# A change to a kernel

A Trainium2 kernel in raw Bass. Each change is traced through the code before it is run; then its result is given, and at the end why.

## The inputs

From the reference program:

~~~python
D_MODEL = 1024
BATCH = 1
SEQ = 1024
DEPTH = 1
HEAD_DIM = 64
N_HEADS = D_MODEL // HEAD_DIM
N_HEADS_SB = N_HEADS // 2
N_HEADS_DIL = N_HEADS - N_HEADS_SB
D_SB = N_HEADS_SB * HEAD_DIM
D_DIL = N_HEADS_DIL * HEAD_DIM
D_IN = 3 * D_SB + 3 * D_DIL
D_FF = 2816
DILATED_PATTERNS = ((128, 1), (512, 4), (2048, 16))
BLOCK = 128
ROPE_THETA = 10000.0
RMS_EPS = 1e-6
HALF_STEP = 0.5
kernel_name = 'hybrid_stickbreak_dilated_macaron'
_drawn_inputs = setup_inputs
def setup_inputs(seed: int = 0) -> dict:
    key = jax.random.key(seed)
    ks = jax.random.split(key, 16)
    def normal(k, shape, scale):
        return jax.random.normal(k, shape, jnp.float32) * scale
    def gain(k, shape):
        return 1.0 + 0.02 * jax.random.normal(k, shape, jnp.float32)
    dm, df = D_MODEL ** -0.5, D_FF ** -0.5
    return {
        'x': normal(ks[0], (BATCH, SEQ, D_MODEL), 1.0),
        'ffn1_norm': gain(ks[1], (DEPTH, D_MODEL)),
        'ffn1_w_gate': normal(ks[2], (DEPTH, D_MODEL, D_FF), dm),
        'ffn1_w_up': normal(ks[3], (DEPTH, D_MODEL, D_FF), dm),
        'ffn1_w_down': normal(ks[4], (DEPTH, D_FF, D_MODEL), df),
        'mix_norm': gain(ks[5], (DEPTH, D_MODEL)),
        'w_in': normal(ks[6], (DEPTH, D_MODEL, D_IN), dm),
        'sb_out_norm': gain(ks[7], (DEPTH, D_SB)),
        'dil_out_norm': gain(ks[8], (DEPTH, D_DIL)),
        'w_out': normal(ks[9], (DEPTH, D_MODEL, D_MODEL), dm),
        'ffn2_norm': gain(ks[10], (DEPTH, D_MODEL)),
        'ffn2_w_gate': normal(ks[11], (DEPTH, D_MODEL, D_FF), dm),
        'ffn2_w_up': normal(ks[12], (DEPTH, D_MODEL, D_FF), dm),
        'ffn2_w_down': normal(ks[13], (DEPTH, D_FF, D_MODEL), df),
        'final_norm': gain(ks[14], (D_MODEL,)),
    }
def setup_inputs(seed=0):
    import zlib
    import numpy as np
    out = dict(_drawn_inputs(seed))
    spreads = {}
    factors = {'ffn1_norm': 5.052,
     'sb_out_norm': 5.703,
     'dil_out_norm': 5.956,
     'ffn2_norm': 8.0,
     'final_norm': 2.873}
    for name, (base, spread) in spreads.items():
        noise = np.random.default_rng([zlib.crc32(name.encode()), seed]).standard_normal(out[name].shape)
        drawn = base * np.exp(spread * noise) if base else spread * noise
        out[name] = jnp.asarray(drawn.astype(out[name].dtype))
    for name, factor in factors.items():
        out[name] = (out[name] * factor).astype(out[name].dtype)
    return out
~~~

## The kernel

This version passes the check below. Parts that the changes do not touch are left out, as marked.

~~~python
from contextlib import ExitStack
import numpy as np
import concourse.bass as bass
from concourse import mybir
F32 = mybir.dt.float32
F32R = mybir.dt.float32r
ALU = mybir.AluOpType
ACT = mybir.ActivationFunctionType
P = 128
SEQ = 1024
D = 1024
DFF = 2816
HEAD = 64
HALF = 512
TT = SEQ // P
KT = D // P
CH = 2
PAIRS = 4
GROUP = D // 2
EPS = 1e-6
SCALE = HEAD ** -0.5
NEG = -1e30
class Norm:
    def __init__(self, sem, tag, b, gain, xn_hi, xn_lo):
        self.b, self.gain, self.xn_hi, self.xn_lo = b, gain, xn_hi, xn_lo
        self.square_root = sem(f"{tag}_sum_of_squares_and_root")
        self.rstd = sem(f"{tag}_rstd")
# ... lines 28 to 54 left out
        b, half, f = self.b, r // 2, 4 * (r % 2)
# ... lines 56 to 65 left out
        half, f = r // 2, 4 * (r % 2)
# ... lines 67 to 71 left out
        half, f = r // 2, 4 * (r % 2)
# ... lines 73 to 81 left out
NP = DFF // (2 * P)
# ... lines 83 to 86 left out
RING = 8
# ... lines 88 to 93 left out
DOWN = ((H11, "w00", 0, True, (0, 0)), (H21, "w10", 4, True, (0, 0)), (HS2, T2_AT, 0, False, (0, 1)),
# ... lines 95 to 99 left out
def ffn_block(nc, b, sem, tag, weights, norm, next_norm, t, scratch, x_src, store, load_x=False, next_weights=None,
              final_gain=None):
# ... lines 102 to 105 left out
        raw = (b.w_raw, t.up_raw)
# ... lines 107 to 142 left out
        w_sum, w_hi_done, w_split = sem(f"{tag}_w_sum"), sem(f"{tag}_w_hi_done"), sem(f"{tag}_w_split")
# ... lines 144 to 150 left out
        y_added = sem(f"{tag}_y_added")
        stored = sem(f"{tag}_stored")
# ... lines 153 to 156 left out
        block = ctx.enter_context(nc.Block())
# ... lines 158 to 629 left out
STEPS = 8
SB_KIND, DIL_KIND = 0, 1
HALVES = 6
Q, K, V = 0, 1, 2
PRODUCTS = ((Q, 0), (K, 0), (Q, 1), (K, 1), (V, 0), (V, 1))
ROTATED = 4
ROTATE_BEHIND = 1
UNITS = ((3, 2), (3, 2), (3, 3, 2), (3, 3, 2), (3, 3, 2, 0), (3, 3, 2, 0), (2, 2, 1, 0, 0), (0, 0, 1, 0, 0))
ENDS = {next(s for s in range(STEPS) if sum(map(sum, UNITS[:s + 1])) >= KT * (j + 1)): j for j in range(HALVES)}
# ... lines 639 to 644 left out
def bank_count(s):
    return sum(banks_of(u) for u in range(s))
BANKS = bank_count(STEPS)
# ... lines 648 to 665 left out
def v_turned_in(it, kind, s, project):
    if s == 0:
        return it, kind, 1
    if s == STEPS - 1 and project:
        return it + (kind + 1) // 2, (kind + 1) % 2, 0
    return None
# ... lines 672 to 697 stand in the diff
        w_loaded = [sem(f"w_loaded{i}") for i in range(2)]
        w_hi_done, w_split = sem("w_hi_done"), sem("w_split")
        proj_ready, proj_free = sem("proj_ready"), sem("proj_free")
        sb_hi_done, sb_split = sem("sb_qk_hi_done"), sem("sb_qk_split")
        rot_swapped = [sem(f"rot_swapped{i}") for i in range(2)]
        rot_cos, rot_sin, rot_sum = (sem(f"rot_{n}") for n in ("cos", "sin", "sum"))
        rot_hi_done, rot_split = sem("rot_hi_done"), sem("rot_split")
        z_ready = sem("z_ready")
        gates_ready, products_ready, sb_weights = sem("gates_ready"), sem("products_ready"), sem("sb_weights")
        dil_max, dil_negmax, dil_exp, dil_inv, dil_weights = (
# ... lines 708 to 718 stand in the diff
        values = b.ps[:, BANK_PV, :].rearrange("p (a n c) -> p a n c", a=2, n=2)
        def n_keys(s):
# ... lines 721 to 727 left out
        def pair_of(it, kind, ahead):
            k = kind + ahead
# ... lines 730 to 735 stand in the diff
                n = 3 * kind + piece
                slot = n % 2
                first = address(sp, (6 * it + n) * P)
# ... lines 739 to 747 stand in the diff
                    for part in range(2):
                        src = head * HEAD + part * 32
                        dst = head * HEAD + (1 - part) * 32
                        sp.dma_start(rot_swap[j % 2][dst:dst + 32, :], qk_raw[j % 2][src:src + 32, :]
                                     ).then_inc(rot_swapped[j % 2], 16)
            def store_part(it, kind, part):
                cols = slice(part * HALF, (part + 1) * HALF)
                sp.wait_ge(o_copied, 1 + STEPS * run(it, kind) + 4 * part + 4)
                for head in range(2):
                    first = address(sp, kind * GROUP + it * P + head * HEAD)
                    sp.dma_start(o_dram[bass.ds(first, HEAD), cols], o_stage[:, head, cols]
                                 ).then_inc(o_stored[part], 16)
            def one_run(it, kind, project=True, more=True):
                it1, kind1 = pair_of(it, kind, 1)
                it2, kind2 = pair_of(it, kind, 2)
                if project:
                    load_weights(it1, kind1, V)
                if kind1 == DIL_KIND:
                    swap_halves(it1, kind1, 0)
                    swap_halves(it1, kind1, 1)
                if more:
                    load_weights(it2, kind2, Q)
# ... lines 770 to 787 stand in the diff
            sp.sem_inc(w_loaded[1], 16)
            load_weights(0, 0, V)
            sp.wait_ge(b.x_stored, 16 * TT)
# ... lines 791 to 795 left out
            sp.sem_inc(o_stored[0], 32)
            sp.sem_inc(o_stored[1], 32)
            with sp.Fori(0, PAIRS - 1) as it:
# ... lines 799 to 807 stand in the diff
                for a in range(2):
                    nk = n_keys(s)
                    beta = weight[s % 2][a][:, SEQ - nk:SEQ]
                    pool.wait_ge(products_ready, 2 * STEPS * it + 2 * s + a + 1)
                    pool.tensor_tensor(beta, beta, stay[s % 2][a][:, SEQ - nk + 1:SEQ + 1], ALU.mult
                                       ).then_inc(sb_weights, 1)
            def split_weights(it, kind, piece):
                n = 3 * kind + piece
                slot = n % 2
# ... lines 817 to 819 left out
            def rotate_cos(it, j):
# ... lines 821 to 824 left out
                pool.tensor_tensor(rot_out[:, :], qk_raw[j % 2][:, :], cos_sb[:, half * HALF:(half + 1) * HALF],
                                   ALU.mult).then_inc(rot_cos, 1)
            def projected_lo(it, j):
                piece, half = PRODUCTS[j]
                cols = slice(half * HALF, (half + 1) * HALF)
# ... lines 830 to 866 stand in the diff
                if j == 2:
# ... lines 868 to 872 left out
            with pool.Fori(0, PAIRS - 1) as it:
# ... lines 874 to 880 stand in the diff
                n = 3 * kind + piece
                slot = n % 2
                act.wait_ge(w_loaded[slot], 16 * (3 * it + n // 2 + 1))
# ... lines 884 to 922 left out
            def projected(it, kind, j, bank=BANK_PROJ):
                piece, half = PRODUCTS[j]
                cols = slice(half * HALF, (half + 1) * HALF)
# ... lines 926 to 928 left out
                else:
                    if kind == DIL_KIND:
                        act.wait_ge(rot_split, 1 + ROTATED * it + j - (j > 0))
                    if kind == SB_KIND and (j > 1 or not (isinstance(it, int) and it == 0)):
                        act.wait_ge(sb_split, ROTATED * it + j - (j > 0))
                    act.activation(qk_raw[j % 2][:, :], b.ps[:, bank, :], ACT.Copy).then_inc(proj_free, 1)
                if piece != V and kind == SB_KIND:
                    act.wait_ge(proj_free, 1 + HALVES * run(it, kind) + j + 1)
                    act.activation(qk_hi[kind][piece][:, cols], qk_raw[j % 2][:, :], ACT.Copy).then_inc(sb_hi_done, 1)
# ... lines 938 to 946 stand in the diff
                act.activation(qk_hi[DIL_KIND][piece][:, half * HALF:(half + 1) * HALF], rot_out[:, :],
                               ACT.Copy).then_inc(rot_hi_done, 1)
            def values_low(it, kind, s):
                act.wait_ge(pv_ready, 4 + BANKS * run(it, kind) + bank_count(s + 1))
                act.activation(o_low[:, :, :], values[HEAD:P, :, 0, :], ACT.Copy
                               ).then_inc(o_low_done, 1)
            def step(it, kind, s, project=True, last=False):
                it1, kind1 = pair_of(it, kind, 1)
                nit, nkind, ns = (it, kind, s + 1) if s < STEPS - 1 else (it1, kind1, 0)
                ahead = not (last and s == STEPS - 1)
                leads = nkind == SB_KIND
                if ahead and leads:
                    elementwise(nit, nkind, ns, 0)
                if v_turned_in(it, kind, s, project):
                    i = turn_index(s, -1, True)
                    v_hi_part(*v_turned_in(it, kind, s, project), 1 + TURNS * run(it, kind) + i, BANK_TURN + i % 2)
                for j in range(banks_of(s)):
                    if project and ends_before(s, j):
                        projected(it1, kind1, ENDS[s])
                    weights_hi(it, kind, s, j, project)
                    if values_done(it, kind, s, j):
                        values_low(*values_done(it, kind, s, j))
                    if ahead and not leads and j == 0:
# ... lines 970 to 975 stand in the diff
                    projected(it1, kind1, ENDS[s])
                if project and s == 0:
                    split_weights(it1, kind1, K)
                if project and ENDS.get(s) == 2:
# ... lines 980 to 989 stand in the diff
            norm.hi_part(act, 2, 0)
            for j in range(HALVES):
# ... lines 992 to 1010 left out
        def _(dve):
# ... lines 1012 to 1086 left out
            def step(it, kind, s, project=True, last=False):
                it1, kind1 = pair_of(it, kind, 1)
                nit, nkind, ns = (it, kind, s + 1) if s < STEPS - 1 else (it1, kind1, 0)
                ahead = not (last and s == STEPS - 1)
                rot = None
                if project and kind1 == DIL_KIND and ENDS.get(s - 1, HALVES) < ROTATED:
                    rot = (it1, ENDS[s - 1])
                leads = nkind == DIL_KIND
                if ahead and leads:
                    elementwise(nit, nkind, ns, 0)
                if v_turned_in(it, kind, s, project):
                    i = turn_index(s, -1, True)
                    v_lo_part(*v_turned_in(it, kind, s, project), 1 + TURNS * run(it, kind) + i, BANK_TURN + i % 2)
                for j in range(banks_of(s)):
                    weights_lo(it, kind, s, j, project)
                    if values_done(it, kind, s, j):
                        values_out(*values_done(it, kind, s, j))
                    if ahead and not leads and j == 0:
                        elementwise(nit, nkind, ns, 0)
                    if ahead and j == (0 if leads else min(1, banks_of(s) - 1)):
# ... lines 1107 to 1119 stand in the diff
            norm.lo_part(dve, 2, 0)
            for j in range(HALVES):
                if j == 0:
# ... lines 1123 to 1128 stand in the diff
                for a in range(2):
                    ones = dve.memset(stay[s][a][:, SEQ:SEQ + 1], 1.0)
            ones.then_inc(tables_ready, 1)
# ... lines 1132 to 1141 left out
        def _(pe):
# ... lines 1143 to 1220 left out
            def values_behind(it, kind, s, j, n):
                bank = banks_back(it, kind, s, j, n)
                if bank:
                    it0, kind0, s0, _ = bank
                    weighted_values(*bank, not (isinstance(it0, int) and it0 == PAIRS - 1 and kind0 == DIL_KIND))
            def step(it, kind, s, proj=True, last=False):
                it1, kind1 = pair_of(it, kind, 1)
                nit, nkind, ns = (it, kind, s + 1) if s < STEPS - 1 else (it1, kind1, 0)
                if not (last and s == STEPS - 1):
                    scores(nit, nkind, ns)
                if v_turned_in(it, kind, s, proj):
                    i = turn_index(s, -1, True)
                    turn_v(*v_turned_in(it, kind, s, proj), BANK_TURN + i % 2, 1 + TURNS * run(it, kind) + i - 1)
# ... lines 1234 to 1246 stand in the diff
            pe.sem_inc(proj_free, 1)
            pe.sem_inc(proj_ready, 1)
            pe.sem_inc(pv_ready, 4)
            pe.sem_inc(o_copied, 1)
            pe.sem_inc(rot_split, 1)
# ... lines 1252 to 1270 left out
def stage_free(it, kind, s):
    v_turn = not (isinstance(it, int) and it == PAIRS - 1 and kind == DIL_KIND)
    if s < 2:
        n = turn_index(s + STEPS - 2, banks_of(s + STEPS - 2) - 1, True) + 1 - TURNS
    else:
        n = turn_index(s - 2, banks_of(s - 2) - 1, v_turn) + 1
# ... lines 1277 to 1436 stand in the diff
    def __init__(self, sb, work=None):
        self.work = sb("work", [P, TT * D]) if work is None else work
        self.xr_hi, self.xr_lo = (sb(f"x_operands_{n}", [P, 3, 4, HALF], F32R) for n in ("hi", "lo"))
        self.wr_hi, self.wr_lo = (sb(f"w_ring_{n}", [P, 4, HALF], F32R) for n in ("hi", "lo"))
# ... lines 1441 to 1443 left out
def constants():
    half = HEAD // 2
    inv_freq = np.float32(10000.0) ** (-np.arange(half, dtype=np.float32) / np.float32(half))
    ang = (np.arange(SEQ, dtype=np.float32)[None, :] * inv_freq[:, None]).astype(np.float32).astype(np.float64)
    cos, sin = np.cos(ang).astype(np.float32), np.sin(ang).astype(np.float32)
# ... lines 1449 to 1453 left out
    mask = np.stack([neg[row], neg[row + HEAD], ident[row], ident[row + HEAD]], axis=1)
# ... lines 1455 to 1458 left out
    log_count = np.where(count > 0, np.log(np.maximum(count, 1.0)) / SCALE, NEG).astype(np.float32)
    return {"ident_c": ident, "mask_c": mask, "log_count_c": log_count, "cos_c": cos_rows, "sin_c": sin_rows}
def build(nc, a, out):
    x_dram = nc.dram_tensor("x_between", [SEQ, D], F32, kind="Internal").ap()
    o_dram = nc.dram_tensor("o_between", [D, SEQ], F32, kind="Internal").ap()
    with ExitStack() as ctx:
        def sem(name):
            return ctx.enter_context(nc.semaphore(name))
        def sb(name, shape, dt=F32):
            return ctx.enter_context(nc.sbuf_tensor(name, shape, dt))
        b = Buffers()
        b.ps = ctx.enter_context(nc.psum_tensor("banks", [P, 8, HALF], F32))
        b.ident = sb("ident_sb", [P, P])
        gains = sb("gains_sb", [P, 4, KT])
        b.eps, b.sumsq, b.root, b.rstd = sb("eps", [P, 1]), sb("sumsq", [P, TT]), sb("root", [P, TT]), sb("rstd", [P, TT])
        b.scaled = sb("scaled_rows", [P, 4, D])
        b.w_raw = sb("w_raw", [P, CH, KT, P])
        b.w_hi = [sb(f"w_hi{t}", [P, KT, P], F32R) for t in range(CH)]
        b.w_lo = [sb(f"w_lo{t}", [P, KT, P], F32R) for t in range(CH)]
        b.first_pair = [sb(f"first_{n}", [P, KT, SEQ], F32R) for n in ("hi", "lo")]
# ... lines 1479 to 1482 left out
        mix_norm = Norm(sem, "mix_norm", b, gains[:, 1, :], *b.first_pair)
        ffn2_norm = Norm(sem, "ffn2_norm", b, gains[:, 3, :], None, None)
        final_norm = Norm(sem, "final_norm", b, None, None, None)
        scratch = (nc.dram_tensor("h_operands", [NP, P, 7, HALF], F32, kind="Internal").ap(),
                   nc.dram_tensor("down_operands", [NP, P, 2, 2, HALF], F32, kind="Internal").ap())
        with ExitStack() as first:
# ... lines 1489 to 1504 stand in the diff
    import concourse.bacc as bacc
    from concourse.bass_utils import run_bass_kernel_spmd as run
# ... lines 1507 to 1515 left out
        "mix_norm": feature_tiles(i["mix_norm"]),
# ... lines 1517 to 1533 left out
~~~

## The check

Each version is built for the chip and then run in the instruction-level simulator with its race detector on. The run must end, and the outputs must be finite and agree with the reference within bounds. A version can fail by a data race, a semaphore race, a deadlock, NaN or inf, wrong values, a read of memory that it has not written, or a refusal by the build. The simulator fills memory that was never written with NaN and refuses most reads of bytes that still belong to an earlier tile.

## Change 1, to the kernel above

~~~diff
--- before.py
+++ after.py
@@ -672,26 +672,51 @@
 def units_between(s, j):
     start = sum(map(sum, UNITS[:s])) + sum(UNITS[s][:j])
     return start, start + UNITS[s][j]
-def heads_block(nc, b, sem, norm, w_in, mask, log_count, cos, sin, o_dram, w_out, group_gain):
+OUT_TILES = 4
+OUT_SUMS = ((0, 1, 2), (3, 4), (5, 6), (7,))
+SUMS_IN_SLOT = {9: 0, 18: 1}
+SUMS_BEHIND = {15: 2, 19: 3}
+FIRST_SLOT = 10
+IN_SLOTS = BANKS - FIRST_SLOT
+TILE_IN_SLOT = {3: 0, 4: 1, 6: 2, 8: 3, 14: 4, 18: 5}
+PRODUCTS_OUT = 4 * TT
+def slot_of(s, j):
+    return bank_count(s) + j
+def heads_block(nc, outer, b, sem, norm, w_in, mask, log_count, cos, sin, o_dram, w_out, group_gain, x_dram):
     with ExitStack() as ctx:
         def sb(name, shape, dt=F32):
             return ctx.enter_context(nc.sbuf_tensor(f"heads_{name}", shape, dt))
-        cos_sb, sin_sb = sb("cos", [P, SEQ]), sb("sin", [P, SEQ])
+        with ExitStack() as early:
+            def until_last_run(name, shape, dt=F32):
+                return early.enter_context(nc.sbuf_tensor(f"heads_{name}", shape, dt))
+            stay = [[until_last_run(f"stay{s}{a}", [P, SEQ + 1]) for a in range(2)] for s in range(2)]
+            cos_sb, sin_sb = until_last_run("cos", [P, SEQ]), until_last_run("sin", [P, SEQ])
+            mask_f, mask_r = until_last_run("mask_f", [P, 4, P]), until_last_run("mask_r", [P, 4, P], F32R)
+            rot_swap = [until_last_run(f"rot_swap{i}", [P, HALF]) for i in range(2)]
+            qk_raw = [until_last_run(f"qk_raw{i}", [P, HALF]) for i in range(2)]
+            rot_out = until_last_run("rot_out", [P, HALF])
+            v_turned = until_last_run("v_feature_major", [P, HALF])
+            sb_hi = [until_last_run(f"{n}_hi0", [P, SEQ], F32R) for n in "qk"]
+            sb_lo = [until_last_run(f"{n}_lo0", [P, SEQ], F32R) for n in "qk"]
+            sb_v = until_last_run("v_both0", [P, TT, 2, P], F32R)
+        b.x_second = outer.enter_context(nc.sbuf_tensor("x_second", [P, TT * D], F32))
+        b.x = b.x_second[:, :].rearrange("p (t d) -> p t d", d=D)
+        o_raw, o_sq = [sb(f"o_raw{i}", [P, KT, P]) for i in range(2)], sb("o_sq", [P, 2, KT // 2, P])
+        o_hi = [sb(f"o_hi{i}", [P, KT, P], F32R) for i in range(2)] + b.w_hi
+        o_lo = [sb(f"o_lo{i}", [P, KT, P], F32R) for i in range(2)] + b.w_lo
+        o_fold = sb("o_fold", [P, OUT_TILES, 2, P])
+        sb("pad", [P, 64])
+        unit = sb("ones", [P, 1])
+        root, rstd = sb("root", [P, 2 * TT]), sb("rstd", [P, 2 * TT])
         log_count_sb = sb("log_count", [P, SEQ])
-        mask_f = sb("mask_f", [P, 4, P])
         wt = sb("wt", [P, 4, 4, 2, P], F32R)
         o_stage = sb("o_stage", [HEAD, 2, SEQ])
         w_raw, w_hi, w_lo = [b.w_raw[:, i, :, :] for i in range(2)], b.w_hi, b.w_lo
-        qk_hi = [[sb(f"{n}_hi{kind}", [P, SEQ], F32R) for n in "qk"] for kind in range(2)]
-        qk_lo = [[sb(f"{n}_lo{kind}", [P, SEQ], F32R) for n in "qk"] for kind in range(2)]
-        v_both = [sb(f"v_both{kind}", [P, TT, 2, P], F32R) for kind in range(2)]
+        qk_hi = [sb_hi, [sb(f"{n}_hi1", [P, SEQ], F32R) for n in "qk"]]
+        qk_lo = [sb_lo, [sb(f"{n}_lo1", [P, SEQ], F32R) for n in "qk"]]
+        v_both = [sb_v, sb("v_both1", [P, TT, 2, P], F32R)]
         o_low = sb("o_low", [HEAD, 2, P])
-        v_turned = sb("v_feature_major", [P, HALF])
         weight = [[b.scaled[:, 2 * s + a, :] for a in range(2)] for s in range(2)]
-        stay = [[sb(f"stay{s}{a}", [P, SEQ + 1]) for a in range(2)] for s in range(2)]
-        qk_raw = [sb(f"qk_raw{i}", [P, HALF]) for i in range(2)]
-        rot_swap, rot_out = [sb(f"rot_swap{i}", [P, HALF]) for i in range(2)], sb("rot_out", [P, HALF])
-        mask_r = sb("mask_r", [P, 4, P], F32R)
         row_max, neg_max, row_sum, row_inv = (sb(n, [P, 4]) for n in ("row_max", "neg_max", "row_sum", "row_inv"))
         tables_loaded = sem("tables_loaded")
         tables_ready = sem("tables_ready")
@@ -708,11 +733,17 @@
             sem(f"dil_{n}") for n in ("max", "negmax", "exp", "inv", "weights"))
         scores_seen = sem("dil_scores_seen")
         turned, turn_hi_done, turn_split = sem("turned"), sem("turn_hi_done"), sem("turn_split")
-        out_w_loaded = [sem(f"out_w_loaded{i}") for i in range(2)]
+        out_w_loaded = [sem(f"out_w_loaded{i}") for i in range(KT // 2)]
         out_w_hi_done, out_w_gained, out_w_split = (sem(f"out_w_{n}") for n in ("hi_done", "gained", "split"))
         pv_ready, o_low_done, o_low_sum, o_copied = (
             sem("pv_ready"), sem("o_low_done"), sem("o_low_sum"), sem("o_copied"))
         o_stored = [sem(f"o_stored{h}") for h in range(2)]
+        o_loaded = [sem(f"out_o_loaded{i}") for i in range(2)]
+        x_loaded = [sem(f"out_x_loaded{t}") for t in range(TT // 2)]
+        o_hi_done, o_split, o_squared = sem("out_o_hi_done"), sem("out_o_split"), sem("out_o_squared")
+        o_halved, o_folded, x_stored = sem("out_o_halved"), sem("out_o_folded"), sem("out_x_stored")
+        ones_set, sums_ready, root_done, rstd_done = (sem(f"out_{n}") for n in ("ones", "sums", "root", "rstd"))
+        y_ready, y_added = sem("out_y_ready"), sem("out_y_added")
         block = ctx.enter_context(nc.Block())
         BANK_PV, BANK_TURN, BANK_PROJ = 4, 5, 7
         z_banks = [b.ps[:, 2 * a:2 * a + 2, :].rearrange("p a c -> p (a c)") for a in range(2)]
@@ -730,6 +761,16 @@
             return it + k // 2, k % 2
         def run(it, kind):
             return 2 * it + kind
+        BANK_OUT, BANK_SUM = 7, 3
+        def out_bank(m):
+            return BANK_OUT if m < IN_SLOTS else m % 3
+        def sums_bank(i):
+            return BANK_OUT if i == 0 else BANK_SUM
+        def sums_columns(i):
+            first = 2 * OUT_SUMS[i][0]
+            return slice(first, first + 2 * len(OUT_SUMS[i]))
+        def out_w_raw(f):
+            return (b.w_raw[:, f, :, :].rearrange("p k c -> p (k c)") if f < 2 else b.x[:, f, :])
         @block.sync
         def _(sp):
             def load_weights(it, kind, piece):
@@ -739,9 +780,30 @@
                 sp.wait_ge(w_split, 2 + 6 * it + n - 1)
                 sp.dma_start(w_raw[slot][:, :, :], w_in[bass.ds(first, P), :].rearrange(
                     "p (k c) -> p k c", k=KT)).then_inc(w_loaded[slot], 16)
-            def load_out_weights(f):
-                sp.dma_start(b.w_raw[:, f % 2, :, :], w_out[f * P:(f + 1) * P, :].rearrange(
-                    "p (k c) -> p k c", k=KT)).then_inc(out_w_loaded[f % 2], 16)
+            def load_out_weights(i):
+                to = b.w_raw[:, :, :, :].rearrange("p t k c -> p t (k c)") if i == 0 else b.x[:, 2 * i:2 * i + 2, :]
+                sp.dma_start(to, w_out[2 * i * P:2 * (i + 1) * P, :].rearrange("(t p) d -> p t d", p=P)
+                             ).then_inc(out_w_loaded[i], 16)
+            def load_x(pair):
+                sp.dma_start(b.x[:, 2 * pair:2 * pair + 2, :], x_dram[2 * pair * P:2 * (pair + 1) * P, :].rearrange(
+                    "(t p) d -> p t d", p=P)).then_inc(x_loaded[pair], 16)
+            def load_o(t):
+                if t >= 2:
+                    sp.wait_ge(o_split, t - 1)
+                    sp.wait_ge(o_squared, t - 1)
+                sp.dma_start(o_raw[t % 2][:, 0:KT - 1, :], o_dram[0:D - P, t * P:(t + 1) * P].rearrange(
+                    "(f p) c -> p f c", p=P)).then_inc(o_loaded[t % 2], 16)
+            def last_features(t):
+                if t >= 2:
+                    sp.wait_ge(o_split, t - 1)
+                    sp.wait_ge(o_squared, t - 1)
+                sp.wait_ge(o_copied, 1 + STEPS * run(PAIRS - 1, DIL_KIND) + t + 1)
+                for head in range(2):
+                    sp.dma_start(o_raw[t % 2][head * HEAD:(head + 1) * HEAD, KT - 1, :],
+                                 o_stage[:, head, t * P:(t + 1) * P]).then_inc(o_loaded[t % 2], 16)
+            def store_x(t):
+                sp.wait_ge(y_added, 4 * t + 4)
+                sp.dma_start(x_dram[t * P:(t + 1) * P, :], b.x[:, t, :]).then_inc(x_stored, 16)
             def swap_halves(it, kind, j):
                 sp.wait_ge(proj_free, 1 + HALVES * run(it, kind) + j + 1)
                 for head in range(2):
@@ -770,18 +832,44 @@
                 if kind1 == DIL_KIND:
                     swap_halves(it1, kind1, 2)
                     swap_halves(it1, kind1, 3)
-                if not project:
-                    for f in range(2, KT):
-                        sp.wait_ge(out_w_split, f - 1)
-                        load_out_weights(f)
                 store_part(it, kind, 0)
                 if more:
                     load_weights(it2, kind2, K)
-                elif project:
-                    sp.wait_ge(w_split, 2 + 6 * PAIRS)
-                    load_out_weights(0)
-                    load_out_weights(1)
-                store_part(it, kind, 1)
+                    store_part(it, kind, 1)
+            def last_run():
+                sp.wait_ge(w_split, 2 + 6 * PAIRS)
+                load_out_weights(0)
+                sp.wait_ge(sb_weights, 2 * STEPS * PAIRS)
+                sp.wait_ge(rot_split, 1 + ROTATED * PAIRS)
+                for i in range(1, KT // 2):
+                    load_out_weights(i)
+                load_x(0)
+                store_part(PAIRS - 1, SB_KIND, 1)
+                sp.wait_ge(pv_ready, 4 + BANKS * run(PAIRS - 1, DIL_KIND))
+                for part in range(2):
+                    sp.wait_ge(o_stored[part], 32 * 2 * PAIRS)
+                load_o(0)
+                load_o(1)
+                last_features(0)
+                last_features(1)
+                for t in range(2, 4):
+                    load_o(t)
+                    last_features(t)
+                load_o(4)
+                sp.wait_ge(out_w_split, KT)
+                for pair in range(1, TT // 2):
+                    load_x(pair)
+                load_o(5)
+                last_features(4)
+                last_features(5)
+                store_x(0)
+                load_o(6)
+                last_features(6)
+                store_x(1)
+                load_o(7)
+                last_features(7)
+                for t in range(2, TT):
+                    store_x(t)
             sp.sem_inc(w_split, 4)
             sp.sem_inc(w_hi_done, 2)
             sp.sem_inc(w_loaded[0], 16)
@@ -799,9 +887,8 @@
                 one_run(it, SB_KIND)
                 one_run(it, DIL_KIND)
             one_run(PAIRS - 1, SB_KIND, more=False)
-            one_run(PAIRS - 1, DIL_KIND, project=False, more=False)
-            for h in range(2):
-                sp.wait_ge(o_stored[h], 32 * (2 * PAIRS + 1))
+            last_run()
+            b.x_stored = x_stored
         @block.gpsimd
         def _(pool):
             def products(it, s):
@@ -830,37 +917,56 @@
                 pool.wait_ge(sb_hi_done, ROTATED * it + j + 1)
                 pool.tensor_tensor(qk_lo[SB_KIND][piece][:, cols], qk_raw[j % 2][:, :],
                                    qk_hi[SB_KIND][piece][:, cols].bitcast(F32), ALU.subtract).then_inc(sb_split, 1)
-            def step(it, kind, s, project=True, last=False):
+            def step(it, kind, s):
                 it1, kind1 = pair_of(it, kind, 1)
                 if s < STEPS - 1:
                     if kind == SB_KIND:
                         products(it, s + 1)
-                elif not last and kind1 == SB_KIND:
+                elif kind1 == SB_KIND:
                     products(it1, 0)
-                if project and ENDS.get(s, HALVES) < ROTATED:
+                if ENDS.get(s, HALVES) < ROTATED:
                     if kind1 == DIL_KIND:
                         rotate_cos(it1, ENDS[s])
                     else:
                         projected_lo(it1, ENDS[s])
-                if project and s == 0:
+                if s == 0:
                     split_weights(it1, kind1, K)
-                if project and ENDS.get(s) == 2:
+                if ENDS.get(s) == 2:
                     split_weights(it1, kind1, V)
-                if more_after(it, project) and ENDS.get(s) == 3:
+                if more_after(it, True) and ENDS.get(s) == 3:
                     split_weights(*pair_of(it, kind, 2), Q)
             def split_out_weights(f):
-                raw = b.w_raw[:, f % 2, :, :].rearrange("p k c -> p (k c)")
+                raw = out_w_raw(f)
                 pool.wait_ge(out_w_hi_done, f + 1)
                 pool.tensor_tensor(raw, raw, group_gain[:, f:f + 1].to_broadcast([P, D]), ALU.mult
                                    ).then_inc(out_w_gained, 1)
-                pool.wait_ge(out_w_gained, f + 1)
+                pool.wait_ge(out_w_gained, f // 2 + 1)
                 pool.tensor_tensor(norm.xn_lo[:, f, :], raw, norm.xn_hi[:, f, :].bitcast(F32), ALU.subtract
                                    ).then_inc(out_w_split, 1)
-            def one_run(it, kind, project=True, last=False):
+            def result_tile(t):
+                pool.wait_ge(o_hi_done, t + 1)
+                pool.tensor_tensor(o_lo[t % OUT_TILES][:, :, :], o_raw[t % 2][:, :, :],
+                                   o_hi[t % OUT_TILES][:, :, :].bitcast(F32), ALU.subtract).then_inc(o_split, 1)
+                pool.wait_ge(o_squared, t + 1)
+                pool.tensor_tensor(o_sq[:, :, 0:2, :], o_sq[:, :, 0:2, :], o_sq[:, :, 2:4, :], ALU.add
+                                   ).then_inc(o_halved, 1)
+                pool.wait_ge(o_halved, t + 1)
+                if t >= OUT_TILES:
+                    pool.wait_ge(sums_ready, 1 if t < 7 else 2)
+                pool.tensor_tensor(o_fold[:, t % OUT_TILES, :, :], o_sq[:, :, 0, :], o_sq[:, :, 1, :], ALU.add
+                                   ).then_inc(o_folded, 1)
+            def one_run(it, kind):
                 for s in range(STEPS):
-                    step(it, kind, s, project, last)
-                    if last:
-                        split_out_weights(s)
+                    step(it, kind, s)
+            def last_run():
+                split_out_weights(0)
+                split_out_weights(2)
+                result_tile(0)
+                split_out_weights(4)
+                result_tile(1)
+                split_out_weights(6)
+                for t in range(2, TT):
+                    result_tile(t)
             for j in range(HALVES):
                 if j < ROTATED:
                     projected_lo(0, j)
@@ -874,7 +980,7 @@
                 one_run(it, SB_KIND)
                 one_run(it, DIL_KIND)
             one_run(PAIRS - 1, SB_KIND)
-            one_run(PAIRS - 1, DIL_KIND, project=False, last=True)
+            last_run()
         @block.scalar
         def _(act):
             def split_weights(it, kind, piece):
@@ -938,9 +1044,23 @@
             def split_out_weights(f):
                 if f == 0:
                     act.wait_ge(proj_ready, 1 + HALVES * 2 * PAIRS)
-                act.wait_ge(out_w_loaded[f % 2], 16 * (f // 2 + 1))
-                act.activation(norm.xn_hi[:, f, :], b.w_raw[:, f % 2, :, :].rearrange("p k c -> p (k c)"), ACT.Copy,
-                               scale=group_gain[:, f:f + 1]).then_inc(out_w_hi_done, 1)
+                act.wait_ge(out_w_loaded[f // 2], 16)
+                act.activation(norm.xn_hi[:, f, :], out_w_raw(f), ACT.Copy, scale=group_gain[:, f:f + 1]
+                               ).then_inc(out_w_hi_done, 1)
+            def result_tile(t):
+                act.wait_ge(o_loaded[t % 2], 48 * (t // 2 + 1))
+                if t >= OUT_TILES:
+                    act.wait_ge(y_ready, 4 * (t - OUT_TILES + 1))
+                act.activation(o_hi[t % OUT_TILES][:, :, :], o_raw[t % 2][:, :, :], ACT.Copy).then_inc(o_hi_done, 1)
+                if t > 0:
+                    act.wait_ge(o_folded, t)
+                act.activation(o_sq[:, :, :, :].rearrange("p g f c -> p (g f) c"), o_raw[t % 2][:, :, :], ACT.Square
+                               ).then_inc(o_squared, 1)
+            def roots(i):
+                cols = sums_columns(i)
+                act.wait_ge(sums_ready, i + 1)
+                act.activation(root[:, cols], b.ps[:, sums_bank(i), 0:cols.stop - cols.start], ACT.Sqrt,
+                               scale=1.0 / GROUP, bias=b.eps[:, 0:1]).then_inc(root_done, 1)
             def rotated_hi(it, j):
                 piece, half = PRODUCTS[j]
                 act.wait_ge(rot_sum, ROTATED * it + j + 1)
@@ -970,6 +1090,10 @@
                         elementwise(nit, nkind, ns, 0)
                     if ahead and j == (0 if leads else min(1, banks_of(s) - 1)):
                         elementwise(nit, nkind, ns, 1)
+                    if last and slot_of(s, j) in TILE_IN_SLOT:
+                        result_tile(TILE_IN_SLOT[slot_of(s, j)])
+                    if last and slot_of(s, j) in SUMS_IN_SLOT:
+                        roots(SUMS_IN_SLOT[slot_of(s, j)])
                 if project and kind1 == DIL_KIND and ENDS.get(s - 1, HALVES) < ROTATED:
                     rotated_hi(it1, ENDS[s - 1])
                 if project and ends_before(s, banks_of(s)):
@@ -980,10 +1104,15 @@
                     split_weights(it1, kind1, V)
                 if more_after(it, project) and ENDS.get(s) == 3:
                     split_weights(*pair_of(it, kind, 2), Q)
-                if last:
-                    split_out_weights(s)
+                if last and 2 * s < KT:
+                    split_out_weights(2 * s)
+                    split_out_weights(2 * s + 1)
                 if last and s == STEPS - 1:
                     values_low(it, kind, s)
+                    result_tile(6)
+                    result_tile(7)
+                    for i in sorted(SUMS_BEHIND.values()):
+                        roots(i)
             def one_run(it, kind, first=0, end=STEPS, project=True, last=False):
                 for s in range(first, end):
                     step(it, kind, s, project, last)
@@ -1107,13 +1236,50 @@
                         elementwise(nit, nkind, ns, 1)
                     if j == min(ROTATE_BEHIND, banks_of(s) - 1) and rot:
                         rotate(*rot)
+                    if last:
+                        behind_slot(slot_of(s, j))
                 if ahead and nkind == DIL_KIND:
                     normalize(nit, ns, 0)
                     normalize(nit, ns, 1)
                 if rot:
                     rotated_lo(*rot)
+                if last and 0 < s <= KT // 2:
+                    split_out_weights(2 * s - 1)
                 if last and s == STEPS - 1:
+                    for m in range(IN_SLOTS, IN_SLOTS + 2):
+                        add_product(m)
                     values_out(it, kind, s)
+                    for m in range(IN_SLOTS + 2, PRODUCTS_OUT):
+                        for i in SUMS_BEHIND.values():
+                            if m == 4 * OUT_SUMS[i][0]:
+                                reciprocals(i)
+                        add_product(m)
+            def split_out_weights(f):
+                dve.wait_ge(out_w_hi_done, f + 1)
+                dve.scalar_tensor_tensor(out=norm.xn_lo[:, f, :], in0=out_w_raw(f), scalar=group_gain[:, f:f + 1],
+                                         in1=norm.xn_hi[:, f, :].bitcast(F32), op0=ALU.mult, op1=ALU.subtract
+                                         ).then_inc(out_w_split, 1)
+            def reciprocals(i):
+                cols = sums_columns(i)
+                dve.wait_ge(root_done, i + 1)
+                dve.reciprocal(rstd[:, cols], root[:, cols]).then_inc(rstd_done, 1)
+                dve.wait_ge(rstd_done, i + 1)
+            def add_product(m):
+                t, half, group = m // 4, m % 4 // 2, m % 2
+                at = b.x[:, t, half * HALF:(half + 1) * HALF]
+                if m % 8 == 0:
+                    dve.wait_ge(x_loaded[t // 2], 16)
+                dve.wait_ge(y_ready, m + 1)
+                if group == 1:
+                    dve.wait_ge(y_added, m)
+                dve.scalar_tensor_tensor(out=at, in0=b.ps[:, out_bank(m), :],
+                                         scalar=rstd[:, 2 * t + group:2 * t + group + 1], in1=at,
+                                         op0=ALU.mult, op1=ALU.add).then_inc(y_added, 1)
+            def behind_slot(slot):
+                if slot in SUMS_IN_SLOT:
+                    reciprocals(SUMS_IN_SLOT[slot])
+                if slot >= FIRST_SLOT:
+                    add_product(slot - FIRST_SLOT)
             def one_run(it, kind, first=0, end=STEPS, project=True, last=False):
                 for s in range(first, end):
                     step(it, kind, s, project, last)
@@ -1123,6 +1289,7 @@
                     norm.lo_part(dve, 3, 0)
                 if j == 4:
                     v_lo_part(0, 0, 0, 0, BANK_TURN + 1)
+            dve.memset(unit[:, :], 1.0).then_inc(ones_set, 1)
             dve.wait_ge(tables_loaded, 16 * 4)
             dve.tensor_copy(mask_r[:, :, :], mask_f[:, :, :])
             for s in range(2):
@@ -1234,13 +1401,61 @@
                 for j in range(banks_of(s)):
                     if proj:
                         project(it1, kind1, *units_between(s, j))
+                    if last:
+                        in_slot(slot_of(s, j))
                     turn_weights(it, kind, s, j, proj)
                     values_behind(it, kind, s, j, 2)
                 if proj:
                     project(it1, kind1, *units_between(s, banks_of(s)))
                 if last and s == STEPS - 1:
+                    out_product(IN_SLOTS)
                     values_behind(it, kind, s, banks_of(s) - 1, 1)
+                    out_product(IN_SLOTS + 1)
                     values_behind(it, kind, s, banks_of(s) - 1, 0)
+                    for m in range(IN_SLOTS + 2, PRODUCTS_OUT):
+                        out_product(m)
+                        if m in SUMS_BEHIND:
+                            sums(SUMS_BEHIND[m])
+            def sums(i):
+                if i == 0:
+                    pe.wait_ge(ones_set, 1)
+                if i == 1:
+                    pe.wait_ge(dil_max, 2 * STEPS * PAIRS)
+                if i > 1:
+                    pe.wait_ge(root_done, i)
+                pe.wait_ge(o_folded, OUT_SUMS[i][-1] + 1)
+                for n, t in enumerate(OUT_SUMS[i]):
+                    for group in range(2):
+                        c = 2 * n + group
+                        last = pe.matmul(b.ps[:, sums_bank(i), c:c + 1], o_fold[:, t % OUT_TILES, group, :], unit[:, :],
+                                         start=(c == 0), stop=True, skip_group_check=True)
+                last.then_inc(sums_ready, 1)
+            def out_product(m):
+                t, half, group = m // 4, m % 4 // 2, m % 2
+                cols = slice(half * HALF, (half + 1) * HALF)
+                hi, lo = o_hi[t % OUT_TILES], o_lo[t % OUT_TILES]
+                out = b.ps[:, out_bank(m), :]
+                if m == 0:
+                    pe.wait_ge(out_w_split, KT)
+                    pe.wait_ge(root_done, 1)
+                elif m < IN_SLOTS:
+                    pe.wait_ge(y_added, m)
+                if m == IN_SLOTS:
+                    pe.wait_ge(dil_max, 2 * STEPS * PAIRS)
+                if m >= IN_SLOTS + 3:
+                    pe.wait_ge(y_added, m - 2)
+                pe.wait_ge(o_split, t + 1)
+                for i in range(KT // 2):
+                    f = group * (KT // 2) + i
+                    pe.matmul(out, hi[:, f, :], norm.xn_hi[:, f, cols], start=(i == 0), stop=False)
+                    pe.matmul(out, hi[:, f, :], norm.xn_lo[:, f, cols], start=False, stop=False)
+                    last = pe.matmul(out, lo[:, f, :], norm.xn_hi[:, f, cols], start=False, stop=(i == KT // 2 - 1))
+                last.then_inc(y_ready, 1)
+            def in_slot(slot):
+                if slot in SUMS_IN_SLOT:
+                    sums(SUMS_IN_SLOT[slot])
+                if slot >= FIRST_SLOT:
+                    out_product(slot - FIRST_SLOT)
             def one_run(it, kind, first=0, end=STEPS, proj=True, last=False):
                 for s in range(first, end):
                     step(it, kind, s, proj, last)
@@ -1277,160 +1492,6 @@
     return 1 + TURNS * (2 * it + kind) + n
 def more_after(it, project):
     return project and not (isinstance(it, int) and it == PAIRS - 1)
-OQ = 256
-def output_block(nc, b, sem, w_split_buffers, o_split_buffers, o_dram, x_dram):
-    with ExitStack() as ctx:
-        def sb(name, shape, dt=F32):
-            return ctx.enter_context(nc.sbuf_tensor(f"out_{name}", shape, dt))
-        (w_hi, w_lo), (o_hi, o_lo) = w_split_buffers, o_split_buffers
-        o_raw = [b.scaled[:, i, :].rearrange("p (f c) -> p f c", c=OQ) for i in range(4)]
-        o_sq = sb("o_sq", [P, KT, OQ])
-        ones = sb("ones", [P, 1])
-        root, rstd = sb("root", [P, 2 * TT]), sb("rstd", [P, 2 * TT])
-        o_loaded = [sem(f"out_o_loaded{i}") for i in range(4)]
-        x_loaded = [sem(f"out_x_loaded{t}") for t in range(TT // 2)]
-        o_hi_done, o_split, o_squared = sem("out_o_hi_done"), sem("out_o_split"), sem("out_o_squared")
-        o_halved, o_folded, stored = sem("out_o_halved"), sem("out_o_folded"), sem("out_x_stored")
-        ones_set, sums_ready, root_done, rstd_done = (sem(f"out_{n}") for n in ("ones", "sums", "root", "rstd"))
-        y_ready, y_added = sem("out_y_ready"), sem("out_y_added")
-        block = ctx.enter_context(nc.Block())
-        QUARTERS = SEQ // OQ
-        BANK_SUM = (7, 4, 5, 6)
-        SUMS_BEHIND = {1: 0, 3: 1, 9: 2, 15: 3}
-        def features(group):
-            return slice(group * (KT // 2), (group + 1) * (KT // 2))
-        COLS = 2 * OQ // P
-        @block.sync
-        def _(sp):
-            def load_o(q):
-                for group in range(2):
-                    n = 2 * q + group
-                    if n >= 4:
-                        sp.wait_ge(o_split, n - 3)
-                        sp.wait_ge(o_squared, n - 3)
-                    sp.dma_start(o_raw[n % 4], o_dram[group * GROUP:(group + 1) * GROUP, q * OQ:(q + 1) * OQ]
-                                 .rearrange("(f p) c -> p f c", p=P)).then_inc(o_loaded[n % 4], 16)
-            def load_x(pair):
-                sp.dma_start(b.x[:, 2 * pair:2 * pair + 2, :], x_dram[2 * pair * P:2 * (pair + 1) * P, :].rearrange(
-                    "(t p) d -> p t d", p=P)).then_inc(x_loaded[pair], 16)
-            load_o(0)
-            load_x(0)
-            load_o(1)
-            load_x(1)
-            load_o(2)
-            load_o(3)
-            load_x(2)
-            load_x(3)
-            for t in range(TT):
-                sp.wait_ge(y_added, 4 * t + 4)
-                sp.dma_start(x_dram[t * P:(t + 1) * P, :], b.x[:, t, :]).then_inc(stored, 16)
-            b.x_stored = stored
-        @block.gpsimd
-        def _(pool):
-            for n in range(2 * QUARTERS):
-                first = n % 2 * (KT // 2)
-                pool.wait_ge(o_squared, n + 1)
-                pool.tensor_tensor(o_sq[:, first:first + 2, :], o_sq[:, first:first + 2, :],
-                                   o_sq[:, first + 2:first + 4, :], ALU.add).then_inc(o_halved, 1)
-                pool.wait_ge(o_halved, n + 1)
-                pool.tensor_tensor(o_sq[:, first, :], o_sq[:, first, :], o_sq[:, first + 1, :], ALU.add
-                                   ).then_inc(o_folded, 1)
-        @block.scalar
-        def _(act):
-            def quarter(q):
-                for group in range(2):
-                    n = 2 * q + group
-                    act.wait_ge(o_loaded[n % 4], 16 * (q // 2 + 1))
-                    act.activation(o_hi[:, features(group), q * OQ:(q + 1) * OQ], o_raw[n % 4], ACT.Copy
-                                   ).then_inc(o_hi_done, 1)
-                for group in range(2):
-                    n = 2 * q + group
-                    if q > 0:
-                        act.wait_ge(sums_ready, q)
-                    act.activation(o_sq[:, features(group), :], o_raw[n % 4], ACT.Square).then_inc(o_squared, 1)
-            def roots(q):
-                act.wait_ge(sums_ready, q + 1)
-                act.activation(root[:, q * COLS:(q + 1) * COLS], b.ps[:, BANK_SUM[q], 0:COLS], ACT.Sqrt,
-                               scale=1.0 / GROUP, bias=b.eps[:, 0:1]).then_inc(root_done, 1)
-            quarter(0)
-            roots(0)
-            quarter(1)
-            for t in range(TT):
-                if t in (1, 3):
-                    roots(t // 2 + 1)
-                    quarter(t // 2 + 2)
-                if t == 4:
-                    roots(3)
-        @block.vector
-        def _(dve):
-            def quarter(q):
-                tok = slice(q * OQ, (q + 1) * OQ)
-                for group in range(2):
-                    n = 2 * q + group
-                    dve.wait_ge(o_hi_done, n + 1)
-                    dve.tensor_tensor(o_lo[:, features(group), tok], o_raw[n % 4],
-                                      o_hi[:, features(group), tok].bitcast(F32), ALU.subtract
-                                      ).then_inc(o_split, 1)
-            def reciprocals(q):
-                cols = slice(q * COLS, (q + 1) * COLS)
-                dve.wait_ge(root_done, q + 1)
-                dve.reciprocal(rstd[:, cols], root[:, cols]).then_inc(rstd_done, 1)
-            dve.memset(ones[:, :], 1.0).then_inc(ones_set, 1)
-            quarter(0)
-            reciprocals(0)
-            quarter(1)
-            for t in range(TT):
-                if t in (1, 3):
-                    reciprocals(t // 2 + 1)
-                    quarter(t // 2 + 2)
-                    dve.wait_ge(o_squared, 2 * (t // 2 + 3))
-                if t == 5:
-                    reciprocals(3)
-                dve.wait_ge(x_loaded[t // 2], 16)
-                if t % 2 == 0:
-                    dve.wait_ge(rstd_done, t // 2 + 1)
-                for half in range(2):
-                    cols = slice(half * HALF, (half + 1) * HALF)
-                    for group in range(2):
-                        m = 4 * t + 2 * half + group
-                        dve.wait_ge(y_ready, m + 1)
-                        if group == 1:
-                            dve.wait_ge(y_added, m)
-                        dve.scalar_tensor_tensor(out=b.x[:, t, cols], in0=b.ps[:, m % 3, :],
-                                                 scalar=rstd[:, 2 * t + group:2 * t + group + 1],
-                                                 in1=b.x[:, t, cols], op0=ALU.mult, op1=ALU.add
-                                                 ).then_inc(y_added, 1)
-        @block.tensor
-        def _(pe):
-            def sums(q):
-                pe.wait_ge(o_folded, 2 * q + 2)
-                for tt in range(OQ // P):
-                    for group in range(2):
-                        c = 2 * tt + group
-                        last = pe.matmul(b.ps[:, BANK_SUM[q], c:c + 1],
-                                         o_sq[:, group * (KT // 2), tt * P:(tt + 1) * P], ones[:, :],
-                                         start=(c == 0), stop=True, skip_group_check=True)
-                last.then_inc(sums_ready, 1)
-            pe.wait_ge(ones_set, 1)
-            for t in range(TT):
-                tok = slice(t * P, (t + 1) * P)
-                for half in range(2):
-                    cols = slice(half * HALF, (half + 1) * HALF)
-                    for group in range(2):
-                        m = 4 * t + 2 * half + group
-                        out = b.ps[:, m % 3, :]
-                        pe.wait_ge(o_split, 2 * (t // 2) + group + 1)
-                        if m >= 3:
-                            pe.wait_ge(y_added, m - 2)
-                        for i in range(KT // 2):
-                            f = group * (KT // 2) + i
-                            pe.matmul(out, o_hi[:, f, tok], w_hi[:, f, cols], start=(i == 0), stop=False)
-                            pe.matmul(out, o_hi[:, f, tok], w_lo[:, f, cols], start=False, stop=False)
-                            last = pe.matmul(out, o_lo[:, f, tok], w_hi[:, f, cols], start=False,
-                                             stop=(i == KT // 2 - 1))
-                        last.then_inc(y_ready, 1)
-                        if m in SUMS_BEHIND:
-                            sums(SUMS_BEHIND[m])
 class Buffers:
     pass
 class FfnTiles:
@@ -1489,16 +1550,12 @@
             t = FfnTiles(lambda name, shape, dt=F32: first.enter_context(nc.sbuf_tensor(f"ffn1_{name}", shape, dt)))
             ffn_block(nc, b, sem, "ffn1", (a["ffn1_w_gate"], a["ffn1_w_up"], a["ffn1_w_down"]), ffn1_norm, mix_norm,
                       t, scratch, a["x"], x_dram, load_x=True, next_weights=a["w_in"])
-        heads_block(nc, b, sem, mix_norm, a["w_in"], a["mask_c"], a["log_count_c"], a["cos_c"], a["sin_c"], o_dram,
-                    a["w_out"], gains[:, 2, :])
-        with nc.sbuf_tensor("x_second", [P, TT * D], F32) as work:
-            b.x = work[:, :].rearrange("p (t d) -> p t d", d=D)
-            with (nc.sbuf_tensor("out_o_hi", [P, KT, SEQ], F32R) as o_hi,
-                  nc.sbuf_tensor("out_o_lo", [P, KT, SEQ], F32R) as o_lo):
-                output_block(nc, b, sem, b.first_pair, (o_hi, o_lo), o_dram, x_dram)
+        with ExitStack() as outer:
+            heads_block(nc, outer, b, sem, mix_norm, a["w_in"], a["mask_c"], a["log_count_c"], a["cos_c"], a["sin_c"],
+                        o_dram, a["w_out"], gains[:, 2, :], x_dram)
             with ExitStack() as second:
                 t = FfnTiles(lambda name, shape, dt=F32: second.enter_context(
-                    nc.sbuf_tensor(f"ffn2_{name}", shape, dt)), work)
+                    nc.sbuf_tensor(f"ffn2_{name}", shape, dt)), b.x_second)
                 ffn_block(nc, b, sem, "ffn2", (a["ffn2_w_gate"], a["ffn2_w_up"], a["ffn2_w_down"]), ffn2_norm,
                           final_norm, t, scratch, x_dram, out, final_gain=a["final_norm"])
 def kernel(**inputs):
~~~

### Trace

1. Hunks in diff order.
 - New tables: `OUT_TILES`, `OUT_SUMS`, slot maps. An `early` stack holds stay, cos/sin, masks, rotation buffers, `v_turned` and the SB q/k/v. It is released, and `x_second`, `o_raw`, `o_sq`, `o_hi`, `o_lo`, `o_fold`, `pad` take the space.
 - Semaphores: four `out_w_loaded`, plus the `out_*` set. PSUM: bank 7, banks 0–2 by `m % 3`, bank 3 for sums.
 - sync: `load_out_weights` in pairs, `load_x`, `load_o`, `last_features`, `store_x`, `last_run`.
 - gpsimd: even weight splits and `result_tile`. scalar: hi parts, squares, roots. vector: odd splits, `reciprocals`, `add_product`. tensor: `sums`, `out_product`.
 - `output_block` removed; `build` calls with `outer`.

2. Slot numbers. `banks_of` is left out. UNITS row lengths less one give 1,1,2,2,3,3,4,4, so BANKS=20, step starts are 0,1,2,4,6,9,12,16, and IN_SLOTS=10. Largest keys 18 and 19 fit.

3. Overlay bytes per partition. Early: stay to 16484, cos/sin from 16512 to 24704, masks to 28800, rot_swap to 32896, qk_raw to 36992, rot_out to 39040, v_turned to 41088, sb_hi to 49280, sb_lo to 57472, sb_v to 65664. Late: x_second to 32768, o_raw to 40960, o_sq to 45056, o_hi to 53248, o_lo to 61440, o_fold to 65536, pad to 65792. `unit`, whose memset runs at the start of the block, lies past 65664. Do the later tensors (`log_count`, `wt`) overlap an early one? No, they lie higher still.

4. Space. Visible persistent: 512+128+100+16384+24576+65536=107236. Heads: 65792 plus 4096+16384+8192+16384+8192+1024=54272, plus about 200: 120264. Sum 227500, below 224 KiB = 229376. The old total was about 227124 and built; growth is under 400 bytes. Lines 1479–1482 are left out, so the margin of 1876 is not exact.

5. Does the weight load reach x too early? `load_out_weights(1..3)` and `load_x(0)` cover stay, cos, sin, masks and most of rot_swap. They follow `sb_weights >= 64` (8 steps × 2 × 4, all SB products, and so all SB scores and mask matmuls) and `rot_split >= 17` (1+16, every rotation). `mask_r` in a DIL score would be exposed, but the score lines are left out; `log_count` itself carries NEG where the count is 0, so DIL has its own mask.

6. Does `load_o(1)` overwrite `v_turned`? o_raw[1] is 36864–40960, over v_turned 39040–41088. `v_turned_in(s == 0)` still turns half 1 in step 0 of the last run. `load_o` follows `pv_ready >= 144`. With `values_behind(..., 2)`, run 6's bank 19 is multiplied in slot 1 of run 7, after `turn_v` in TensorE's program order. The Trainium skill's PSUM page says MATMULs start and complete in program order, so the turn has finished reading. The same wait covers sb_v, under o_lo and o_fold.

7. Output reads. `o_stored` starts at 32 and run 0..6 add 32 each: 256 = 32*8, so both halves of seven runs have landed before o_dram rows 0..895 are read. The store moved from `one_run` for `more=False` is issued in `last_run`. The last 128 features come from `o_stage` after `o_copied >= 58+t`. No run-7 store overwrites or needs `o_stage`.

8. `o_loaded`: one load plus two halves give 48 a tile; ACT waits 48, 96, 144, 192. Could tile t+2 add before tile t is seen? `load_o(t)` waits `o_split` and `o_squared` at t-1, after tile t-2 is consumed. The full sum is needed, which the DMA page of the Trainium skill demands for a landed transfer.

9. Weight splits. ACT does f=0,1 at step 0 through 6,7 at step 3; Pool f=0,2,4,6 with gained waits 1,2,3,4; DVE f=1,3,5,7 at steps 1..4. Two engines increment `out_w_split`, but every wait is for 8, all of them. `load_x(1..3)` over raw tiles 2..7 waits the same 8. `xn_hi` is written after `proj_ready >= 49`, and w_hi/w_lo as tiles 2 and 3 come later on ACT, Pool behind `o_hi_done`.

10. Can the slots hang? Tile 0 is called at ACT slot 3; step 0's bank 0 is multiplied at slot 2, so its copy is reachable. Tiles 1, 2, 3 have last banks 1, 3, 5 and are called at 4, 6, 8. Pool's order 0,2,tile 0,4,tile 1,6,tile 2 matches ACT's. `sums(0)` at PE slot 9 needs tile 2 from ACT slot 6. Product 0 at slot 10 needs `root_done 1` (ACT slot 9) and split 8 (DVE end of step 4, slot 8). Tile 4 at slot 14 needs y_ready 4, products of slots 10–13; tile 5 at 18 needs 8, slots 10–17. SP's `store_x(0)` needs y_added 4 before tile 6 loads, and `store_x(1)` 8 before tile 7; both are met in the slots. Each wait points backward.

11. Tail. Products 10, 11, 12 take banks 1, 2, 0; m=13 waits y_added 11, which frees bank 1. `sums(2)` after m=15 needs o_folded 7: tile 6 needs y_ready 12, already issued. `sums(3)` after m=19 needs tile 7 (y_ready 16) and root 3. DVE takes reciprocals 2 at m=20 and 3 at m=28. Tiles 12..19 use sum 1, tiles 3 and 4. No circle.

12. Could bank 0–3 still be read when only `dil_max >= 64` is awaited? DVE's masked max is what reads the scores there and increments `dil_max`, and both `sums(1)` at slot 18 and m=10 wait for its 64. Bank 7's last projection reader is earlier on ACT than the tiles summed; `y_added m` orders each product there.

13. Folding. Pool overwrites o_fold slots 0,1,2 after sums_ready 1 and slot 3 after 2, matching OUT_SUMS. `o_sq` is rewritten after `o_folded t`; o_hi after y_ready 4(t-3). Root columns 0–6, 6–10, 10–14, 14–16 are disjoint. Each vector accumulate has one PSUM input; Pool touches SBUF only.

14. Weighing. No step leaves a fault. The riskiest access is `load_o(1)` over `v_turned`, closed by `sp.wait_ge(pv_ready, 4 + BANKS * run(PAIRS - 1, DIL_KIND))`. Remaining doubt lies in left-out score lines and the tight space. The forecast is a pass.

Verdict before the run: it passes the check (chance of passing: 83 in 100).

### Result

The version passed the check. It also gave the right result on a Trainium2 chip.

## Why change 1 passed

A near version failed with a data race:

~~~text
RaceCondition: Single-core race (core 0)
WRITE(heads_qk_raw0) without proper synchronization with prior op READ(ffn1_work) that updates ffn1_stored to 112, but this WRITE only waited on ffn1_stored >= 0. The prior op is SDMA packets on HWDGE queue of SP (qSPDynamicHW) engines 0,1,2,3,4,5,6,7,8,9,10,11,12,13,14,15 (#240 on engine 0).
Prior Instruction I-590 :  SP DMACopy wait:S[ffn1_y_added]>=27 out=[dt.float32@x_between_set+786432:[[1024, 128], [1, 1024]]] in=[dt.float32@ffn1_work_set+6144:[[8192, 128], [1, 1024]]] queue=qSPDynamicHW mode=Copy oob_is_err=True cce_op=AluOpType.bypass single_packet=False ant_dge_precooked=True  update:S[ffn1_stored]+=16
[cut]
~~~

From that version to this one:

~~~diff
--- before.py
+++ after.py
@@ -692,9 +692,9 @@
             stay = [[until_last_run(f"stay{s}{a}", [P, SEQ + 1]) for a in range(2)] for s in range(2)]
             cos_sb, sin_sb = until_last_run("cos", [P, SEQ]), until_last_run("sin", [P, SEQ])
+            mask_f, mask_r = until_last_run("mask_f", [P, 4, P]), until_last_run("mask_r", [P, 4, P], F32R)
+            rot_swap = [until_last_run(f"rot_swap{i}", [P, HALF]) for i in range(2)]
             qk_raw = [until_last_run(f"qk_raw{i}", [P, HALF]) for i in range(2)]
-            rot_swap = [until_last_run(f"rot_swap{i}", [P, HALF]) for i in range(2)]
             rot_out = until_last_run("rot_out", [P, HALF])
             v_turned = until_last_run("v_feature_major", [P, HALF])
-            mask_f, mask_r = until_last_run("mask_f", [P, 4, P]), until_last_run("mask_r", [P, 4, P], F32R)
             sb_hi = [until_last_run(f"{n}_hi0", [P, SEQ], F32R) for n in "qk"]
             sb_lo = [until_last_run(f"{n}_lo0", [P, SEQ], F32R) for n in "qk"]
@@ -706,5 +706,5 @@
         o_lo = [sb(f"o_lo{i}", [P, KT, P], F32R) for i in range(2)] + b.w_lo
         o_fold = sb("o_fold", [P, OUT_TILES, 2, P])
-        sb("pad", [P, 8])
+        sb("pad", [P, 64])
         unit = sb("ones", [P, 1])
         root, rstd = sb("root", [P, 2 * TT]), sb("rstd", [P, 2 * TT])
~~~

The place where it could most easily have broken is the reuse of FFN1's memory. `ffn1_work` holds eight 4096-byte rows per partition, 32768 bytes, and SP's last stores may still be reading it when the heads block begins.

The message names such a store: offset 6144 elements is byte 24576, so it reads 24576–28672, and its count of 112 = 7*16 makes it the seventh. With both allocations starting at the same place, as the code suggests, the near version put `qk_raw` straight after stay and cos/sin, so `heads_qk_raw0` held 24704–26752, inside that row. ScalarE fills it with `act.activation(qk_raw[j % 2][:, :], ...)` and had waited on `ffn1_stored` only for 0.

Here `mask_f, mask_r` and `rot_swap` stand before it, so `qk_raw` starts at 32896, past 32768. What now lies under the stores is cos/sin, the masks, `rot_swap` and stay. SP issues `sp.wait_ge(b.x_stored, 16 * TT)`; the table loads likely follow it in left-out lines, and the mask copy and the memsets of `stay` wait for `tables_loaded`.

In the earlier kernel `qk_raw` came after `stay`, over 100000 bytes in. The rule, an overwrite must be ordered after the DMA's read, comes from the message; the addresses come from the code.

The trace in hindsight. The forecast was right, but the risk the near version exposes was not closed. Step 3 computed the deciding fact, `qk_raw` from 32896, yet compared addresses only inside the heads block, never with `ffn1_work`. Step 14's "riskiest access" was therefore another one.

Step 12 is false in "orders each product there": product 0 waits for `out_w_split` and `root_done`, and of bank 7's products only 1–9 wait for `y_added`. Step 11's "Tiles 12..19" are products 12..19.

Step 4 measured 227500 against 229376; the SBUF page gives about 208 KiB usable, 212992, which that sum exceeds. The build accepted it, which settles the space doubt. Steps 2, 4, 5, 6 and 12 rest partly on left-out lines.

To carry over. When a change reorders buffers that reuse an earlier block's memory, lay their byte ranges over that block's tiles whose DMA stores may still be reading, and check that the first writer of each overlapped buffer is ordered after the store semaphore.
